# A change to a kernel

A Trainium2 kernel in raw Bass. Each change is traced through the code before it is run; then its result is given, and at the end why.

## The inputs

From the reference program:

~~~python
D_MODEL = 1024
BATCH = 1
SEQ = 256
DEPTH = 2
SC_GROUPS = 8
SC_WIDTH = 512
SC_WIDTH_CONV = 3
CF_GROUPS = 8
CF_WIDTH = 512
CF_WIDTH_CONV = 31
EV_IN = 3 * SC_WIDTH + 2 * CF_WIDTH
EV_OUT_IN = SC_WIDTH + CF_WIDTH
LRU_HEADS = 8
LRU_WIDTH = 512
LRU_BLOCK = LRU_WIDTH // LRU_HEADS
LRU_CONV = 4
LRU_C = 8.0
DIL_PATTERNS = ((128, 1), (512, 4), (2048, 16))
N_DIL_GROUPS = len(DIL_PATTERNS)
DIL_HEADS = 4
DIL_HEAD_DIM = 64
DIL_OUT = DIL_HEADS * DIL_HEAD_DIM
DIL_QKV = N_DIL_GROUPS * DIL_OUT
ATTN_BLOCK = 128
OD_IN = 2 * LRU_WIDTH + 3 * DIL_QKV
OD_OUT_IN = LRU_WIDTH + DIL_OUT
D_FF = 2816
FFN_CONV = 3
N_EVEN = (DEPTH + 1) // 2
N_ODD = DEPTH // 2
EPS = 1e-6
MIX_WIDTH = D_MODEL
POOL_WIDTH = MIX_WIDTH // 2
POOL_WINDOWS = (2, 4, 8, 16)
POOL_GROUPS = len(POOL_WINDOWS)
POOL_GC = POOL_WIDTH // POOL_GROUPS
N_HEADS = 4
QK_NOPE = 128
QK_ROPE = 64
V_HEAD = 128
QK_HEAD = QK_NOPE + QK_ROPE
MLA_WIDTH = N_HEADS * V_HEAD
Q_LORA = 384
KV_LORA = 256
Q_BLOCK = 128
def setup_inputs(seed=0):
    out = dict(first_inputs(seed))
    for name, value in second_inputs(seed + 1).items():
        if name != "x":
            out[name + "_2"] = value
    return out
def setup_inputs(seed=0):
    import zlib
    import numpy as np
    out = dict(_drawn_inputs(seed))
    spreads = {}
    factors = {'ev_cf_conv_b': 4.728,
     'ev_cf_ln_b': 8.0,
     'od_lru_conv_b': 3.863,
     'od_lru_ba': 32.679,
     'od_lru_bx': 8.0,
     'od_q_norm_g': 8.0,
     'od_k_norm_g': 8.0,
     'ffn_conv_b': 8.0,
     'ada_b_2': 6.86,
     'ffn1_norm_2': 8.0,
     'mix_norm_2': 6.043,
     'pool_scale_2': 6.293,
     'q_a_norm_2': 8.0,
     'kv_a_norm_2': 8.0,
     'ffn2_norm_2': 8.0}
    for name, (base, spread) in spreads.items():
        noise = np.random.default_rng([zlib.crc32(name.encode()), seed]).standard_normal(out[name].shape)
        drawn = base * np.exp(spread * noise) if base else spread * noise
        out[name] = __import__('jax').numpy.asarray(drawn.astype(out[name].dtype))
    for name, factor in factors.items():
        out[name] = (out[name] * factor).astype(out[name].dtype)
    return out
~~~

## The kernel

This version passes the check below. Parts that the changes do not touch are left out, as marked.

~~~python
from contextlib import ExitStack
import concourse.bass as bass
from concourse import mybir
F32 = mybir.dt.float32
F32R = mybir.dt.float32r
BF16 = mybir.dt.bfloat16
I32 = mybir.dt.int32
ALU = mybir.AluOpType
ACT = mybir.ActivationFunctionType
AX = mybir.AxisListType
P = 128
D = 1024
S = 256
KD = D // P
F = 2816
FB = 256
NFB = F // FB
# ... lines 18 to 24 left out
N_ADA = 18
# ... lines 26 to 80 left out
def const_layout():
    at = 0
# ... lines 83 to 87 left out
NCONST = const_layout()
NFIRST = 2 * P + 2
NSEL = 12 * 64
# ... lines 91 to 133 left out
class Steps:
    def __init__(self, eng, sem):
        self.eng, self.sem, self.n = eng, sem, 0
    def mark(self, ins):
        ins.then_inc(self.sem, 1)
        self.n += 1
        return self.n
    def wait(self, n):
        self.eng.wait_ge(self.sem, n)
    def link(self, ins):
        self.wait(self.mark(ins))
def stream():
    base, n = {}, 0
    for name, k in ([("ev_in", 10), ("ev_out", 4), ("ffn0", 33), ("od_in", 13), ("od_out", 4), ("ffn1", 33)]
                    + [(f"{s}{l}", k) for l in range(2) for s, k in
                       (("fa", 33), ("w_in", 5), ("q_b", 2), ("kv_b", 1), ("w_out", 4), ("fb", 33))]):
        base[name] = n
        n += k
    return base, n
U0, NUNITS = stream()
FFNS = ["ffn0", "ffn1", "fa0", "fb0", "fa1", "fb1"]
UNIT_SIZE = {}
for _l in range(2):
    UNIT_SIZE[U0[f"w_in{_l}"] + 2] = KD * 192
# ... lines 158 to 163 stand in the diff
OD_ORDER = list(range(13))
W_ORDER = [2, 3, 4, 0, 1]
FILL, _n = {}, 0
for _name, _k in ([("mix0", 4), ("y_ev", 4), ("ffn0", 4), ("mix1", 4), ("y_od", 3), ("ffn1", 4)]
                  + [(f"{_s}{_l}", _k) for _l in range(2) for _s, _k in
                     (("fa", 4), ("w", 4), ("cqn", 1), ("yw", 4), ("fb", 4))]):
# ... lines 170 to 172 left out
NORMS = ["mix0", "ffn0", "mix1", "ffn1", "fa0", "w0", "fb0", "fa1", "w1", "fb1", "final"]
# ... lines 174 to 177 left out
ADA_SUMS = {"ffn0": 4, "ffn1": 3, "fa0": 4, "fb0": 3, "fa1": 4}
ADA_GAP = {"od": 4, "fa0": 3, "w0": 4, "fa1": 3, "w1": 4}
AC_AT = {"ffn0": 0, "ffn1": 0, "fa0": 1536, "fb0": 0, "fa1": 1536}
ADA_FROM = dict(zip(ADA_GAP, ADA_SUMS))
# ... lines 182 to 198 left out
def build(nc, A, const, out):
    ctx = ExitStack()
    with ctx:
# ... lines 202 to 209 left out
        X = sb("X", [P, KD, S])
# ... lines 211 to 213 left out
        Z = sb("Z", [P, 6720])
        WK = sb("WK", [P, 4608])
# ... lines 216 to 225 left out
        AR = sb("AR", [P, D])
        PR = sb("PR", [P, (NPG - 1) * P + PG_ROWS[-1]])
        MOD = sb("MOD", [P, N_ADA * KD])
        CN = sb("CN", [P, NCONST])
        GM = sb("GM", [P, 6, KD])
        HG = sb("HG", [P, 4, KD])
        CA = sb("CA", [P, KD])
        SM = sb("SM", [P, 48])
# ... lines 234 to 236 left out
        RS = sb("RS", [P, 512])
# ... lines 238 to 240 left out
        PS = ctx.enter_context(nc.psum_tensor("PS", [P, 8, 512], F32))
        def bank(i, a=0, n=512, rows=slice(0, P)):
            return PS[rows, i, a:a + n]
        def banks(i, n):
            return PS[:, i:i + n, :].rearrange("p b c -> p (b c)")
        def cn(name, rows=P):
            a, n = CONST[name]
            return CN[0:rows, a:a + n]
        def pc(name, i=0, n=1):
            return PR[:, PCOL[name] + i:PCOL[name] + i + n]
# ... lines 251 to 259 left out
        mixn_in, const2_in, sel_in = sem("mixn_in"), sem("const2_in"), sem("sel_in")
# ... lines 261 to 286 left out
        fh_ready, fl_ready = sem("fh_ready"), sem("fl_ready")
        z_out = sem("z_out")
        o_done = sem("o_done")
        events = {}
        def ev(name):
            if name not in events:
# ... lines 293 to 299 stand in the diff
            for r, (b, heads) in enumerate(((0, (0, 1, 2, 3)), (1, (0, 1)), (1, (2, 3)))):
                nk = b + 1
                w = 3 * nk * P
                sc, va = [], []
                for i, h in enumerate(heads):
                    half = slice(64 * (h % 2), 64 * (h % 2) + 64)
# ... lines 306 to 313 stand in the diff
                            chain.append((v, (i * w) // P + g * nk + kb))
                    va.append((PS[half, 7, (h // 2) * P:(h // 2 + 1) * P], chain))
                sc.sort(key=lambda e: (e[0] // w) % 2)
                m = mask[:, :, P:2 * P] if b == 0 else mask
                out.append({"b": b, "heads": heads, "w": w, "s": 0, "ns": 3, "pt": 3, "o": 7, "scores": sc,
                            "values": va, "S": (r % 2) * 1536, "PT": 3072, "scale": 1.0,
                            "masks": [(0, 3 * nk * P, m)]})
            return out
        def latent_rounds():
            out = []
            for b in range(NB):
                nk = b + 1
                w = nk * P
                sc, va = [], []
                for h in range(QH):
                    half = slice(64 * (h % 2), 64 * (h % 2) + 64)
                    sc.append((h * w, [
                        (Z[:, ML["QN"] + h * S + b * P:][:, 0:P], Z[:, ML["KN"] + h * S:][:, 0:w]),
                        (Z[half, ML["QR"] + (h // 2) * S + b * P:ML["QR"] + (h // 2) * S + (b + 1) * P],
                         Z[half, ML["KR"]:ML["KR"] + w])]))
                    va.append((bank((0, 3)[b], h * P, P),
                               [(Z[:, ML["V"] + kb * 512 + h * P:][:, 0:P], h * nk + kb) for kb in range(nk)]))
                sc.sort(key=lambda e: (e[0] // w) % 2)
                out.append({"b": b, "heads": tuple(range(QH)), "w": w, "s": b, "ns": nk, "pt": 3 - 2 * b, "o": (0, 3)[b],
# ... lines 338 to 352 left out
        def _(sp):
# ... lines 354 to 374 left out
            def load_ffn(name, gate, up, down):
                n0 = U0[name]
                gate, up = (w.rearrange("(k p) n -> p k n", p=P) for w in (gate, up))
# ... lines 378 to 401 left out
            sp.dma_start(CN[:, NFIRST:], const[:, NFIRST:NCONST]).then_inc(const2_in, 16)
# ... lines 403 to 438 left out
        def _(pool):
# ... lines 440 to 447 left out
            def add_squares(name):
                v, sq = 4 * NORMS.index(name), cols(WK, 0, KD)
# ... lines 450 to 456 left out
                    for c in (2, 3):
                        pool.wait_ge(sq_ready, v + c + 1)
                        pool.tensor_tensor(sq[:, 2 * c, :], sq[:, 2 * c, :], sq[:, 2 * c + 1, :],
                                           ALU.add).then_inc(sq_sum, 1)
            for name in ("mix0", "ffn0", "mix1"):
                add_squares(name)
# ... lines 463 to 469 stand in the diff
            pool.dma_start(PW[:], A["pool_w_2"][1].rearrange("g c d -> c g d")).then_inc(aux_in[2], 16)
            for name in ("fb0", "fa1", "w1", "fb1", "final"):
                add_squares(name)
        @block.tensor
        def _(pe):
            mm = pe.matmul
            H, F = (HH, HL), (FH, FL)
            def raw_unit(n, dst, shift, first=None, between=None, narrow=P):
                w = weights(n, KD)
                rows = (P, narrow)
                width = RW if shift else S
                v = 4 * NORMS.index(first) if first else 0
                parts = (range(6), range(6, KD)) if first else (range(KD),)
                for part in parts:
                    for m in range(2):
                        for k in part:
                            if first and m == 0 and k % 2 == 0:
                                pe.wait_ge(hr_ready, v + k // 2 + 1)
                            for a in (0, 1):
                                mm(bank(dst + m, 0, width, slice(0, rows[m])), lhsT=w(a, k, m * P, rows[m]), rhs=XH[:, k, 0:width],
                                   start=k == 0 and a == 0, stop=False, skip_group_check=True)
                if first:
                    between()
                for part in parts:
                    for m in range(2):
                        for k in part:
                            if first and m == 0 and k % 2 == 0:
                                pe.wait_ge(lr_ready, v + k // 2 + 1)
                            last = mm(bank(dst + m, 0, S, slice(0, rows[m])), lhsT=w(0, k, m * P, rows[m]), rhs=XL[:, k, :],
                                      start=False, stop=k == KD - 1, skip_group_check=True)
                last.then_inc(w_used, 1)
            def product(dst, lhs, rhs, k_tiles, first=True, fill=None):
# ... lines 502 to 504 left out
                for i, (k, a, b) in enumerate(order):
                    if fill and k % 2 == 0 and a == 0:
                        pe.wait_ge((hh_ready, h_ready)[b], FILL[fill] + k // 2 + 1)
# ... lines 508 to 510 left out
            def paired(bk, lhs, k_tiles, fill=None):
                if fill:
                    for k in range(k_tiles):
                        if k % 2 == 0:
                            pe.wait_ge(hh_ready, FILL[fill] + k // 2 + 1)
# ... lines 516 to 518 left out
                    for k in range(k_tiles):
                        if k % 2 == 0:
                            pe.wait_ge(h_ready, FILL[fill] + k // 2 + 1)
# ... lines 522 to 529 left out
            def spin(n, bk=5):
                for _ in range(n):
                    mm(pairs(bank(bk), P), lhsT=ZB[:], rhs=over(ZB[:], 4), start=True, stop=True)
            def weights(n, k_tiles, off=0):
                pe.wait_ge(split_done, n + 1 + 6 * off)
                v = [w[:, n % SPL, 0:UNIT_SIZE.get(n, UNIT)].rearrange("p (k n) -> p k n", k=k_tiles)
                     for w in (wh, wl)]
                return lambda part, k, a, m: v[part][:, k, a:a + m]
            def ada_sum_rows(name, bk):
                n, at = ADA_GAP[name], AC_AT[ADA_FROM[name]]
                if ADA[name]:
                    pe.wait_ge(ada_out, ADA[name])
                pe.wait_ge(ada_sum, KD * (ADA[name] + n))
                for h in range(2):
                    for v in range(n):
                        last = mm(bank(bk + h, 0, 512, slice(0, 4)), lhsT=cn("pick")[:, 3 - v:7 - v],
                                  rhs=Z[:, at + v * D + 512 * h:at + v * D + 512 * h + 512], start=v == 0, stop=v == n - 1)
                last.then_inc(ada_rows, 1)
            def ada_turn(name, bk):
                pe.wait_ge(ada_taken, list(ADA_GAP).index(name) + 1)
                for t in range(KD):
                    last = pe.transpose(bank(bk, 4 * t, 4), AR[0:4, t * P:(t + 1) * P], cn("ident")[0:4, 0:4])
                last.then_inc(ada_used, 1)
            def norm(name):
                parts = (0, 4, 6) if name not in SUM_PARTS else (0, 4, 5, 6, 7)
                for i, t in enumerate(parts):
# ... lines 556 to 559 left out
                    last = mm(bank(7, 0, S), lhsT=cn("ones"), rhs=cols(WK, 0, KD)[:, t, :],
                              start=i == 0, stop=i == len(parts) - 1)
                last.then_inc(stat, 1)
            def project(n, bk, k_tiles=KD, fill=None, token=False, narrow=P):
                w = weights(n, k_tiles)
                for m in range(2):
                    if token:
                        last = product(bank(bk, m * S, S), lambda p, k: H[p][:, k, m * P:(m + 1) * P],
                                       lambda p, k: w(p, k, 0, 256), k_tiles)
                    else:
                        c = narrow if m else P
# ... lines 571 to 580 stand in the diff
                            last = mm(bank(bk, m * S, S), lhsT=w(a, k, m * P, P), rhs=H[b][:, k, :],
                                      start=m == 0 and k == 0 and i == 0, stop=False, skip_group_check=True)
                if second:
                    last.then_inc(w_used, 1)
            def ffn(f, name):
                n0, fb = U0[FFNS[f]], f * NFB
                shift = name not in ("ffn0", "ffn1")
                def wide(n, bk, off=0, fill=None):
                    w = weights(n, KD, off)
                    for m in range(2):
                        last = paired(bk + m, lambda p, k: w(p, k, m * P, P), KD, fill=None if m else fill)
                    last.then_inc(w_used, 1)
                def down(n, par, j, off=0, ends=False, begins=False):
                    w = weights(n, 2, off)
                    pe.wait_ge(fl_ready, j + (fb + 2))
                    rhs = lambda b, k: TF[b][:, k, :] if begins else F[b][par][:, k, :]
                    for m in range(KD):
                        for i, (k, a, b) in enumerate((k, a, b) for k in range(2) for a, b in ((0, 0), (0, 1), (1, 0))):
                            last = mm(bank(m // 2, (m % 2) * S, S), lhsT=w(a, k, m * P, P), rhs=rhs(b, k),
# ... lines 600 to 610 left out
                if name == "ffn1":
                    pe.wait_ge(ada_out, ADA["od"] + ADA_GAP["od"])
                pe.wait_ge(root, NORMS.index(name) + 1)
                raw_unit(n0 + 1, 6, shift)
                pe.wait_ge(g_sum, fb + 1)
                raw_unit(n0 + 2, 4, shift)
                pe.wait_ge(u_sum, fb + 1)
                raw_unit(n0 + 3, 6, shift)
                down(n0 + 4, 0, 0, begins=True)
                def block(j, b, off=0):
                    pe.wait_ge(g_sum, j + fb)
# ... lines 622 to 624 left out
                    pe.wait_ge(u_sum, j + fb)
# ... lines 626 to 631 left out
                if name in ADA_GAP:
                    pe.wait_ge(g_sum, fb + NFB)
# ... lines 634 to 673 left out
            pe.transpose(bank(4, 0, KD), AR[0:KD, 640:768], cn("ident")[0:KD, 0:KD]).then_inc(ev("mixn_turned"), 1)
# ... lines 675 to 718 left out
            project(U0["ev_out"] + 3, 3)
            ffn(0, "ffn0")
            def qk_stat(i):
                pe.wait_ge(z_out, 9 + 4 + i + 1)
                mm(bank(7, rows=slice(0, 12)), lhsT=cn("heads")[:, 10 - 2 * i:22 - 2 * i],
                   rhs=WK[:, (i % 2) * 512:(i % 2 + 1) * 512], start=i == 0, stop=i == 5).then_inc(ev("qk_stat"), 1)
            first_units(U0["od_in"], "mix1")
            for u in range(3, 13):
                pe.wait_ge(z_out, 9 + {3: 1, 4: 1, 5: 3, 6: 3}.get(u, u - 3))
                project(U0["od_in"] + u, (u - 3) % 4, fill="mix1" if u == 3 else None, token=u >= 10)
                if u == 3:
                    ada_sum_rows("od", 6)
                if u in (3, 4):
                    pe.wait_ge(aux_in[0], 16 * 16)
                    for t in (2 * u - 6, 2 * u - 5):
# ... lines 734 to 736 left out
                        mm(bank(4 + t % 2, 0, S), lhsT=PW[:, t, :], rhs=T[:, t, :], start=True, stop=True)
                        mm(bank(4 + t % 2, S, S), lhsT=PX[:, t, :], rhs=T[:, t, :], start=True,
                           stop=True).then_inc(ev("lru_gates"), 1)
                if u == 5:
                    ada_turn("od", 6)
                if 5 <= u <= 10:
                    qk_stat(u - 5)
                if u == 11:
                    pe.wait_ge(ev("lru_tanh"), 4)
                    pe.wait_ge(ada_out, ADA["od"] + ADA_GAP["od"])
                    pe.wait_ge(z_out, 20)
# ... lines 748 to 775 stand in the diff
                n0 = U0[f"w_in{l}"]
                raw_unit(n0, 5, True, first=f"w{l}", between=lambda: norm(f"w{l}"))
                raw_unit(n0 + 1, 0, True)
                raw_unit(n0 + 2, 2, True, narrow=64)
                for u in range(3, 5):
                    if u == 4:
                        pe.wait_ge(ev("mq_raw"), 3 * l + 1)
                    project(n0 + u, u + 1, fill=f"w{l}" if u == 3 else None)
                    if u == 3:
                        pe.wait_ge(ev("mq_sq"), 3 * l + 3)
                        for a, c, k in ((0, 0, 3), (3, S, 2)):
                            for t in range(k):
                                last = mm(bank(7, c, S), lhsT=cn("ones"), rhs=cols(WK, 0, 5)[:, a + t, :],
# ... lines 789 to 791 left out
                for i in range(2):
                    w = weights(U0[f"q_b{l}"] + i, 3)
# ... lines 794 to 802 left out
                w = weights(U0[f"kv_b{l}"], 2)
# ... lines 804 to 831 left out
                n0, fill = U0[f"w_out{l}"], f"yw{l}"
# ... lines 833 to 857 left out
        def _(act):
            A_ = act.activation
            act.dma_start(CN[:, 0:NFIRST], const[:, 0:NFIRST]).then_inc(const_in, 16)
            act.dma_start(AR[0:KD, 640:768], A["mix_norm_g"][0].rearrange("(t p) -> t p", p=P)).then_inc(mixn_in, 16)
            act.dma_start(RS[:, S:2 * S].bitcast(I32), A["positions_2"].to_broadcast([P, S])).then_inc(pos_in, 16)
# ... lines 863 to 871 left out
            def raw(name, c, gain, shift=None, after=None):
# ... lines 873 to 881 left out
                for i in {0: (0,), 1: (1,), 2: (), 3: (2, 3)}[c]:
                    A_(cols(WK, 0, KD)[:, 2 * i:2 * i + 2, :], X[:, 2 * i:2 * i + 2, :], ACT.Square).then_inc(sq_ready, 1)
            def ada_take(name, bk):
                act.wait_ge(ada_rows, list(ADA_GAP).index(name) + 1)
                A_(AR[0:4, :].rearrange("p (h c) -> p h c", h=2), PS[0:4, bk:bk + 2, :], ACT.Copy).then_inc(ada_taken, 1)
            def norm(name, shift=None, deferred=None):
# ... lines 888 to 892 left out
                def half(i):
# ... lines 894 to 902 left out
            def fill(chunks, ready):
                for c in chunks:
                    ready(c)
                    A_(HH[:, 2 * c:2 * c + 2, :], T[:, 2 * c:2 * c + 2, :], ACT.Copy).then_inc(hh_ready, 1)
            def out_units(n0, name, gain, shift=None):
                for u in range(4):
                    if u < 3:
                        hi(n0 + u + 3)
                    raw(name, u, gain, shift)
            def ffn(f, chain):
                n0, fb, conv = U0[FFNS[f]], f * NFB, f < 2
                def part(j, par, ng, nu, nd, off=0, mid=None):
                    C = WK[:, par * 512:(par + 1) * 512]
                    G = WK[:, 1024 + par * 512:1536 + par * 512]
                    E = WK[:, 2048 + par * 512:2560 + par * 512]
                    act.wait_ge(w_used, ng + 1 + 6 * off)
                    if not (isinstance(j, int) and j == 0):
                        act.wait_ge(f_ready, j + fb)
# ... lines 921 to 923 left out
                    if conv:
                        act.wait_ge(g_sum, j + (fb + 1))
# ... lines 926 to 932 left out
                    if conv:
                        act.wait_ge(g_tap, 4 * j + (4 * fb + 4))
                    else:
                        act.wait_ge(g_sum, j + (fb + 1))
# ... lines 937 to 944 left out
                    if not (isinstance(j, int) and j == 0):
                        act.wait_ge(fl_ready, j + fb)
                    if not start:
                        A_(pairs(G), PS[:, 6:8, S:], ACT.Copy).then_inc(u_copy, 1)
# ... lines 949 to 951 left out
                    act.wait_ge(f_ready, j + (fb + 2))
                    if isinstance(j, int) and j == 0:
                        A_(TF[0], pairs(G), ACT.Copy).then_inc(fh_ready, 1)
                    else:
                        A_(FP[par][:, 0:512], G, ACT.Copy).then_inc(fh_ready, 1)
# ... lines 957 to 994 left out
            first, second = norm("mix0")
            first()
            def diag(i):
# ... lines 998 to 1000 left out
                A_(DG[:, i % DIAGS, :], cn("ident"), ACT.Copy, scale=pc("cfw", 4 * k + t)).then_inc(ev("cf_diag"), 1)
            n0 = U0["ev_in"]
            for u in range(8):
# ... lines 1004 to 1023 left out
                if u == 5:
# ... lines 1025 to 1028 left out
                    A_(SM[:, 32:36], SM[:, 32:36], ACT.Exp, scale=-1.0).then_inc(ev("lam_exp"), 1)
# ... lines 1030 to 1038 left out
            def ready(c):
                if c < 2:
                    act.wait_ge(ev("y_sc"), 2 * c + 2)
                else:
                    act.wait_ge(ev("y_cf"), 2 * c - 2)
# ... lines 1044 to 1047 left out
            A_(CA[:], pc("c", 0, 8), ACT.Silu).then_inc(ev("silu_c"), 1)
            act.wait_ge(ev("ln_normed"), 1)
            for t in range(4):
                A_(T[:, 4 + t, :], cols(Z, EV["A"], 4)[:, t, :], ACT.Silu, scale=pc("lng", t),
                   bias=pc("lnb", t)).then_inc(ev("y_cf"), 1)
# ... lines 1053 to 1057 left out
            first, second = norm("mix1", deferred=U0["od_in"] + 2)
            n0 = U0["od_in"]
            def lru_tanh(t):
# ... lines 1061 to 1063 left out
                A_(WK[:, 1024 + t * S:1024 + (t + 1) * S], bank(b, S, S), ACT.Tanh, scale=0.5,
                   bias=SM[:, 4 + t:5 + t]).then_inc(ev("lru_tanh"), 1)
            def lru_decay(t):
                act.wait_ge(ev("lru_tanh"), t + 1)
                A_(T[:, 4 + t, :], T[:, 4 + t, :], ACT.Tanh, scale=SM[:, 8 + t:9 + t],
                   bias=SM[:, 8 + t:9 + t]).then_inc(ev("lru_decay"), 1)
            for u in range(13):
# ... lines 1071 to 1079 left out
                elif u < 4:
                    A_(Z[:, OD["G"] + 512 * (u - 2):][:, 0:512], b, ACT.Gelu_apprx_tanh).then_inc(z_out, 1)
                elif u < 10:
                    i = u - 4
                    if i == 0:
                        ada_take("od", 6)
                    A_(Z[:, OD["Q"] + 512 * i:][:, 0:512], b, ACT.Copy).then_inc(ev("qk_out"), 1)
# ... lines 1087 to 1089 left out
                else:
                    A_(cols(Z, OD["V"], 2, QKV)[:, :, 256 * (u - 10):256 * (u - 9)], pairs(b),
                       ACT.Copy).then_inc(z_out, 1)
                if u == 10:
                    act.wait_ge(ev("qk_stat"), 6)
                    A_(RT[0:12, :], bank(7, rows=slice(0, 12)), ACT.Sqrt, bias=cn("eps", 12)).then_inc(ev("qk_root"), 1)
# ... lines 1096 to 1105 left out
                    A_(WK[:, 2048:3072], T[:, 4:8, :].rearrange("p t s -> p (t s)"), ACT.Sqrt).then_inc(ev("lru_sqrt"), 1)
            rounds = dilated_rounds()
            exps, turned = softmax("dil", 0, rounds)
            def taken(r):
                rd = rounds[r]
                act.wait_ge(ev("dil_o"), r + 1)
                t = rd["heads"][0] // 2
# ... lines 1113 to 1118 stand in the diff
            taken(0)
            turned(1)
            exps(2)
# ... lines 1122 to 1133 stand in the diff
                m0 = 72 * l
                gain = lambda i: lambda t: GM[:, 3 * l + i, t:t + 1]
                for c in range(4):
                    if c == 2:
                        ada_take(f"fa{l}", 6)
                    raw(f"fa{l}", c, gain(0), 3 * l, after=U0[("ffn1", "fb0")[l]] + 33)
                ffn(2 + 2 * l, norm(f"fa{l}", shift=m0, deferred=U0[f"fa{l}"] + 2))
                for c in range(4):
                    raw(f"w{l}", c, gain(1), 3 * l + 1, after=U0[f"fa{l}"] + 33)
                first, second = norm(f"w{l}", shift=m0 + 24, deferred=U0[f"w_in{l}"] + 2)
                n0 = U0[f"w_in{l}"]
                for u in range(5):
                    act.wait_ge(w_used, n0 + u + 1)
                    b = bank(u + 1)
                    if u < 2:
# ... lines 1149 to 1155 left out
                        (first, second)[u]()
# ... lines 1157 to 1186 left out
                for b in range(NB):
                    A_(Z[:, ML["V"] + 512 * b:][:, 0:512], bank(5 + 2 * b), ACT.Copy).then_inc(ev("v_out"), 1)
# ... lines 1189 to 1195 left out
                def ready(c):
                    if c < 2:
                        act.wait_ge(ev("y_pool"), 4 * l + 2 * c + 2)
                    else:
                        act.wait_ge(ev("mla_taken"), 2 * l + 2)
# ... lines 1201 to 1219 left out
        def _(dve):
            own = Steps(dve, dv)
            tt, ts, stt = dve.tensor_tensor, dve.tensor_scalar, dve.scalar_tensor_tensor
            def lo(n, off=0):
                if n >= NUNITS:
                    return
                dve.wait_ge(hi_done, n + 1 + 6 * off)
                for dst, src in parts_of(n):
                    last = tt(dst(wl), src, dst(wh).bitcast(F32), ALU.subtract)
                last.then_inc(split_done, 1)
            def ada_read(name, bk=6):
                at, n = ADA[name], ADA_GAP[name]
                dve.wait_ge(ada_used, list(ADA_GAP).index(name) + 1)
                m = MOD[:, KD * at:KD * (at + n)].rearrange("p (v t) -> p v t", t=KD)
                tt(m, bank(bk, 0, 4 * KD).rearrange("p (t v) -> p v t", v=4)[:, 0:n, :], m, ALU.add).then_inc(ada_out, n)
            def raw_lo(name, c, gain):
                at = 4 * NORMS.index(name) + c + 1
                dve.wait_ge(hr_ready, at)
                dve.wait_ge(x_ready, at)
# ... lines 1239 to 1241 left out
            def norm(name, gain, shift=None, deferred=None, before=None):
# ... lines 1243 to 1256 left out
                def rest(c):
# ... lines 1258 to 1262 left out
                    else:
                        for t in (2 * c, 2 * c + 1):
                            last = stt(HL[:, t, :], T[:, t, :], MOD[:, shift + t:shift + t + 1],
# ... lines 1266 to 1271 left out
                def half(c):
# ... lines 1273 to 1276 left out
                return lambda: half(0), lambda: half(2)
            def fill(name, chunks, ready):
                for c in chunks:
                    ready(c)
                    dve.wait_ge(hh_ready, FILL[name] + c + 1)
                    tt(HL[:, 2 * c:2 * c + 2, :], T[:, 2 * c:2 * c + 2, :], HH[:, 2 * c:2 * c + 2, :].bitcast(F32),
                       ALU.subtract).then_inc(h_ready, 1)
            def residual(i, gate, bk):
                if gate is None:
                    x = X[:, 2 * i:2 * i + 2, :]
                    tt(x, pairs(bank(bk)), x, ALU.add).then_inc(x_ready, 1)
                    return
# ... lines 1289 to 1298 stand in the diff
                        lo(n0 + u + 3)
                    if u == 2:
                        raw_lo(name, 2, gain)
            def ada_step(at, at_z, off, k):
                step = KD * at + k
                dve.wait_ge(ada_in[k % ADA_RING], 16 * (step // ADA_RING + 1) + 16 * (KD // ADA_RING) * off)
# ... lines 1305 to 1307 left out
                else:
                    dve.wait_ge(ada_sum, KD * off + step)
                    ins = stt(total, w, CA[:, k:k + 1], total, ALU.mult, ALU.add)
                ins.then_inc(ada_sum, 1)
            def ffn(f, name, gain, gate=None, chain=None, at_end=None):
                n0, fb, conv = U0[FFNS[f]], f * NFB, f < 2
                fc = f * (NFB - 2) - 1
                sums = ADA_SUMS.get(FFNS[f], 0)
                def part(j, par, ng, nu, nd, off=0, ks=(), mid=None):
# ... lines 1317 to 1321 left out
                    G = WK[:, 1024 + par * 512:1024 + (par + 1) * 512]
                    E = WK[:, 2048 + par * 512:2560 + par * 512]
                    start = isinstance(j, int) and j < 2
                    if start:
                        dve.wait_ge(w_used, ng + 1)
                        ins = tt(pairs(E if conv else C), PS[:, 4:6, 0:S], over(RS[:, 0:S], 2), ALU.mult)
# ... lines 1328 to 1333 left out
                    if conv:
                        dve.wait_ge(g_first, j + (fb + 1))
                        for k in (1, 0):
                            d = 2 - k
                            for m in range(2):
                                w = PCOL[f"fcw{f}"] + k * 22 + m
                                if k == 0:
                                    dve.wait_ge(g_tap, 4 * j + (4 * fb + m + 1))
# ... lines 1342 to 1352 left out
                    else:
                        dve.wait_ge(u_copy, j + fc)
                        tt(pairs(G), PS[:, 6:8, 0:S], pairs(G), ALU.add).then_inc(u_sum, 1)
                    dve.wait_ge(g_act, j + (fb + 1))
                    dve.wait_ge(u_sum, j + (fb + 1))
# ... lines 1358 to 1362 left out
                    else:
                        tt(G, G, C, ALU.mult).then_inc(f_ready, 1)
# ... lines 1365 to 1368 left out
                    dve.wait_ge(fh_ready, j + (fb + 1))
                    if isinstance(j, int) and j == 0:
                        tt(TF[1], pairs(G), TF[0].bitcast(F32), ALU.subtract).then_inc(fl_ready, 1)
                    else:
                        tt(FP[par][:, 512:1024], G, FP[par][:, 0:512].bitcast(F32), ALU.subtract).then_inc(fl_ready, 1)
# ... lines 1374 to 1397 left out
            def attention(st, l, rounds):
                R = len(rounds)
                def masked(r):
                    rd = rounds[r]
                    n, w = len(rd["heads"]), rd["w"]
                    c = n * w
                    dve.wait_ge(ev(st + "_scores"), l * R + r + 1)
                    if r >= 2:
                        dve.wait_ge(ev(st + "_pt"), l * R + r - 1)
                    flat = banks(rd["s"], rd["ns"])[:, 0:c]
                    s = WK[:, rd["S"]:rd["S"] + c]
                    if st == "dil":
                        m = mask[:, :, P:2 * P] if rd["b"] == 0 else mask
                        kk = m.shape[2]
                        if rd["b"] == 0:
                            shape = lambda a: a.rearrange("p (h g k) -> p h g k", h=n, k=kk)
                            m = m.unsqueeze(1).to_broadcast([P, n, 3, kk])
                        else:
                            shape = lambda a: a.rearrange("p (h k) -> p h k", h=n)
                            m = cn("mask").unsqueeze(1).to_broadcast([P, n, 3 * kk])
                        ins = tt(shape(s), shape(flat), m, ALU.add)
                    else:
                        m = cn("cmask")[:, 2 * P - w:2 * P].unsqueeze(1).to_broadcast([P, n, w])
                        ins = tt(pairs(s, w), pairs(flat, w), m, ALU.add)
                    ins.then_inc(ev(st + "_masked"), 1)
                    dve.wait_ge(ev(st + "_masked"), l * R + r + 1)
                    c = 16 + 16 * (r % 2)
                    own.link(dve.tensor_reduce(SM[:, c:c + n], pairs(s, w), AX.X, ALU.max))
                    ts(SM[:, c + 4:c + 4 + n], SM[:, c:c + n], -rd["scale"], None, ALU.mult).then_inc(ev(st + "_max"), 1)
                def exps(r):
                    return sum(len(x["heads"]) for x in rounds) * l + sum(len(x["heads"]) for x in rounds[:r + 1])
                def probs(r):
                    rd = rounds[r]
                    n, w = len(rd["heads"]), rd["w"]
                    dve.wait_ge(ev(st + "_exp"), exps(r))
                    c = 16 + 16 * (r % 2)
                    own.link(dve.reciprocal(SM[:, c + 12:c + 12 + n], SM[:, c + 8:c + 8 + n]))
                    for i in range(n):
                        s = WK[:, rd["S"] + i * w:rd["S"] + (i + 1) * w]
                        last = ts(s, s, SM[:, c + 12 + i:c + 13 + i], None, ALU.mult)
                    last.then_inc(ev(st + "_probs"), 1)
                return masked, probs
            dve.memset(SM[:, 15:16], 0.0).then_inc(f_ready, 1)
            dve.memset(SM[:, 14:15], 0.0).then_inc(fl_ready, 1)
# ... lines 1442 to 1461 left out
            dve.tensor_copy(G0[:], bank(4, 0, KD)).then_inc(ev("mixn_out"), 1)
            for i in range(4):
                dve.wait_ge(ev("x_turned"), i + 1)
                dve.tensor_copy(X[:, 2 * i:2 * i + 2, :], pairs(bank(i))).then_inc(x_ready, 1)
# ... lines 1466 to 1470 left out
            first, second = norm("mix0", mixn0, before=1, deferred=2)
# ... lines 1472 to 1483 left out
            V = cols(Z, EV["V"], 4)
            own.mark(dve.memset(U[:, :, 0:30], 0.0))
            padded = own.mark(dve.memset(cols(Z, EV["P"], 4, 2 + S)[:, :, 0:2], 0.0))
            for u, dst in enumerate((Z[:, EV["A"]:EV["A"] + 512], WK[:, 0:512], Z[:, EV["A"] + 512:EV["A"] + 1024])):
                dve.wait_ge(w_used, n0 + u + 1)
                b = (0, 4, 2)[u]
                tt(pairs(dst), PS[:, b:b + 2, 0:S], over(RS[:, 0:S], 2), ALU.mult).then_inc(z_out, 1)
# ... lines 1491 to 1518 left out
            stt(e, lam, -1.0, lam, ALU.mult, ALU.max).then_inc(ev("lam_abs"), 1)
            def lru_cols():
# ... lines 1521 to 1532 left out
                ts(SM[:, 8:12], p, 2.0, None, ALU.mult).then_inc(ev("lru_cols"), 1)
# ... lines 1534 to 1556 left out
            for k in range(3):
                for t in range(4):
# ... lines 1559 to 1561 left out
                    else:
                        own.wait(marks[4 * (k - 1) + t])
                        marks.append(own.mark(stt(C[:, t, :], SP_[:, t, k:k + S], w, C[:, t, :], ALU.mult, ALU.add)))
# ... lines 1565 to 1568 left out
            for i in range(2):
                v = V[:, 2 * i:2 * i + 2, :]
# ... lines 1571 to 1573 left out
            stt(Dv, over(bank(7, 0, S), 4), -1.0 / CF, V, ALU.mult, ALU.add).then_inc(ev("ln_diff"), 1)
            def ready(c):
                if c < 2:
                    dve.wait_ge(ev("y_sc"), 2 * c + 2)
                else:
                    dve.wait_ge(ev("y_cf"), 2 * c - 2)
            fill("y_ev", (0, 1), ready)
            dve.wait_ge(ev("ln_diff"), 1)
            dve.wait_ge(ev("ln_root"), 1)
            own.link(dve.reciprocal(RS[:, 0:S], RT[:, 0:S]))
            tt(Dv, Dv, over(RS[:, 0:S], 4), ALU.mult).then_inc(ev("ln_normed"), 1)
            fill("y_ev", (2, 3), ready)
            ffnn0, mixn1, ffnn1 = lambda t: pc("ffnn0", t), lambda t: pc("mixn1", t), lambda t: pc("ffnn1", t)
            out_units(U0["ev_out"], "ffn0", ffnn0)
            chain = norm("ffn0", ffnn0, deferred=U0["ffn0"] + 2)
            dve.wait_ge(ev("silu_c"), 1)
            ffn(0, "mix1", mixn1, chain=chain)
# ... lines 1591 to 1596 stand in the diff
                dve.wait_ge(w_used, n0 + u + 1)
                b = (0, 4, 2)[u]
                tt(dst, PS[:, b:b + 2, 0:S], over(RS[:, 0:S], 2), ALU.mult).then_inc(z_out, 1)
                if u == 0:
                    first()
                    lo(n0 + 3)
                if u == 1:
                    second()
            lo(n0 + 4)
# ... lines 1606 to 1608 left out
            for k in range(4):
                for t in range(4):
                    w = pc("lcw", 4 * k + t)
                    if k == 0:
                        ins = ts(T[:, t, :], XP[:, t, 0:S], w, pc("lcb", t), ALU.mult, ALU.add)
                    else:
                        own.wait(marks[4 * (k - 1) + t])
                        ins = stt(T[:, t, :], XP[:, t, k:k + S], w, T[:, t, :], ALU.mult, ALU.add)
                    if k == 3:
                        ins.then_inc(ev("lru_xc"), 1)
                    else:
                        marks.append(own.mark(ins))
                if k == 1:
                    lo(n0 + 5)
            lo(n0 + 6)
            lo(n0 + 7)
            TP, XC = T[:, 4:8, :].rearrange("p t s -> p (t s)"), T[:, 0:4, :].rearrange("p t s -> p (t s)")
            TI, SQ, Q = WK[:, 1024:2048], WK[:, 2048:3072], WK[:, 3072:4096]
            lo(n0 + 8)
            dve.wait_ge(ev("lru_decay"), 4)
            own.link(ts(Q, TP, 1.0, None, ALU.add))
            own.link(dve.reciprocal(Q, Q))
            dve.wait_ge(ev("lru_xc"), 4)
            lo(n0 + 9)
            own.mark(stt(TI, TI, 1.0, XC, ALU.add, ALU.mult))
            dve.wait_ge(ev("lru_sqrt"), 1)
            own.link(tt(SQ, SQ, Q, ALU.mult))
            lo(n0 + 10)
            own.mark(tt(TI, TI, SQ, ALU.mult))
            own.link(ts(TP, Q, 2.0, -1.0, ALU.mult, ALU.add))
            lo(n0 + 11)
            for t in range(4):
                c = slice(t * S, (t + 1) * S)
                own.mark(dve.tensor_tensor_scan(SQ[:, c], TP[:, c], TI[:, c], 0.0, ALU.mult, ALU.add))
            lo(n0 + 12)
            dve.wait_ge(z_out, 13)
            own.wait(own.n)
            for t in range(4):
                tt(T[:, t, :], SQ[:, t * S:(t + 1) * S], cols(Z, OD["G"], 4)[:, t, :], ALU.mult).then_inc(ev("y_lru"), 1)
            ada_read("od")
            dve.wait_ge(ada_out, ADA["od"] + ADA_GAP["od"])
            gain_cols(0, 0)
            half_cols(0, 0)
            shift_cols(0, 0)
            shift_cols(0, 1)
            dve.wait_ge(ev("qk_root"), 1)
            dve.reciprocal(RS[0:12, :], RT[0:12, :]).then_inc(ev("qk_r"), 1)
            lo(n0 + 13)
# ... lines 1657 to 1680 stand in the diff
                m0 = 72 * l
                gain = lambda i: lambda t: GM[:, 3 * l + i, t:t + 1]
                half = lambda i: lambda t: HG[:, 2 * l + i, t:t + 1]
                chain = norm(f"fa{l}", gain(0), shift=m0, deferred=U0[f"fa{l}"] + 2, before=U0[f"fa{l}"] + 1)
                def at_end():
                    ada_read(f"fa{l}", 4)
# ... lines 1687 to 1691 left out
                ffn(2 + 2 * l, f"w{l}", gain(1), half(0), chain, at_end)
                first, second = norm(f"w{l}", gain(1), shift=m0 + 24, deferred=U0[f"w_in{l}"] + 2, before=U0[f"w_in{l}"] + 1)
                n0 = U0[f"w_in{l}"]
                for u in range(3):
                    dve.wait_ge(w_used, n0 + u + 1)
                    b = (5, 0, 2)[u]
                    if u < 2:
                        tt(pairs(Z[:, ML["C"] + 512 * u:][:, 0:512]), PS[:, b:b + 2, 0:S], over(RS[:, 0:S], 2), ALU.mult)
                        dve.tensor_reduce(BI[:, 2 * u:2 * u + 2], PS[:, b:b + 2, S:RW], AX.X, ALU.add).then_inc(ev("mq_raw"), 1)
                    else:
                        tt(Z[:, ML["C"] + 1024:][:, 0:S], bank(2, 0, S), RS[:, 0:S], ALU.mult)
                        tt(Z[0:64, ML["KX"]:ML["KX"] + S], PS[0:64, 3, 0:S], RS[0:64, 0:S], ALU.mult)
                        dve.tensor_reduce(BI[:, 4:5], bank(2, S, 2), AX.X, ALU.add)
                        dve.tensor_reduce(BI[0:64, 5:6], PS[0:64, 3, S:RW], AX.X, ALU.add).then_inc(ev("mq_raw"), 1)
                    if u == 0:
                        first()
                        lo(n0 + 3)
# ... lines 1709 to 1717 left out
                for t in range(5):
                    c, g = (0, pc(f"qa{l}", t)) if t < 3 else (S, pc(f"kva{l}", t - 3))
                    stt(ZC[:, t, :], ZC[:, t, :], g, RS[:, c:c + S], ALU.mult, ALU.mult).then_inc(ev("mq_normed"), 1)
# ... lines 1721 to 1754 left out
                own.mark(tt(pairs(t2), pairs(bank(6)), over(SIN[:], 2), ALU.mult))
                own.mark(tt(pairs(QR), pairs(QR), over(COS[:], 2), ALU.mult))
                own.mark(tt(WK[:, 512:768], bank(0, S, S), SIN[:], ALU.mult))
                own.link(tt(KR, bank(0, 0, S), COS[:], ALU.mult))
                own.mark(tt(QR, QR, t2, ALU.add))
# ... lines 1760 to 1762 left out
                lo(n0 + 10)
                dve.wait_ge(ev("pool_full"), l + 1)
                for g in range(4):
                    last = ts(T[:, g, :], bank(1 + g // 2, (g % 2) * S, S), pc(f"ps{l}", g), None, ALU.mult)
                    last.then_inc(ev("y_pool"), 1)
                rounds = latent_rounds()
                masked, probs = attention("mla", l, rounds)
                def ready(c):
                    if c < 2:
                        dve.wait_ge(ev("y_pool"), 4 * l + 2 * c + 2)
                    else:
                        dve.wait_ge(ev("mla_taken"), 2 * l + 2)
                masked(0)
                fill(f"yw{l}", (0, 1), ready)
                probs(0)
# ... lines 1778 to 1784 stand in the diff
                else:
                    ffn(5, "final", None, half(1), chain)
            norm("final", lambda t: pc("fin", t))
INS = ["x", "mix_norm_g", "ffn_norm_g", "ev_w_in", "ev_sc_conv_w", "ev_cf_conv_w", "ev_cf_conv_b", "ev_cf_ln_g",
       "ev_cf_ln_b", "ev_w_out", "od_w_in", "od_lru_conv_w", "od_lru_conv_b", "od_lru_wa", "od_lru_ba",
       "od_lru_wx", "od_lru_bx", "od_lru_lam", "od_q_norm_g", "od_k_norm_g", "od_w_out", "ffn_w_gate",
# ... lines 1791 to 1808 left out
~~~

## The check

Each version is built for the chip and then run in the instruction-level simulator with its race detector on. The run must end, and the outputs must be finite and agree with the reference within bounds. A version can fail by a data race, a semaphore race, a deadlock, NaN or inf, wrong values, a read of memory that it has not written, or a refusal by the build. The simulator fills memory that was never written with NaN and refuses most reads of bytes that still belong to an earlier tile. The race detector takes semaphore waits and drains, with what follows from them, as order. Queue order serves between TensorE's matmuls and transposes, except in the row-tile case below; on another engine it does not order a compute instruction's write after an earlier compute instruction's read, whatever the distance. It also counts as data races, when nothing orders them, two engines on one PSUM bank and 32-partition quadrant, reads included; two matmuls from different row tiles of one tiling mode into one bank and quadrant; and two Pool instructions in which different Q7 cores both read or both write the same 16 partitions, the cores being counted from each operand's start partition. A wait on an engine's compute instruction covers its earlier compute instructions. Most reads of SBUF or PSUM bytes last written under another tensor's name are refused, padding included.

## Change 1, to the kernel above

~~~diff
--- before.py
+++ after.py
@@ -158,6 +158,7 @@
     UNIT_SIZE[U0[f"q_b{_l}"]] = UNIT_SIZE[U0[f"q_b{_l}"] + 1] = 3 * 384
 for _i in range(4):
     UNIT_SIZE[U0["od_out"] + _i] = 6 * 256
+OD_OUT_BANK = [6, 0, 1, 2]
 QK_BANK = [4, 5, 6, 2, 7, 3]
 EV_ORDER = [6, 8, 7, 9, 0, 1, 2, 3, 4, 5]
 EV_BANK = {3: 0, 4: 1, 5: 6, 6: 4, 7: 5, 8: 2, 9: 3}
@@ -293,7 +294,7 @@
                 events[name] = sem("ev_" + name)
             return events[name]
         EV = {"U": 0, "V": 1144, "A": 2168, "B": 3192, "C": 4216, "P": 5240}
-        OD = {"Q": 0, "K": 1536, "V": 3072, "X": 4608, "G": 5644}
+        OD = {"Q": 0, "K": 1536, "V": 3072, "X": 4608, "G": 5644, "QO": 4608}
         ML = {"C": 0, "KX": 1280, "QN": 1536, "QR": 2560, "KN": 3072, "KR": 4096, "V": 4352, "U": 5632}
         def dilated_rounds():
             out = []
@@ -306,8 +307,8 @@
                     chain = []
                     for g in range(3):
                         c = (2 * g + h // 2) * S
-                        q = Z[half, OD["Q"] + c + b * P:OD["Q"] + c + (b + 1) * P]
-                        k = Z[half, OD["K"] + c:OD["K"] + c + nk * P]
+                        q = Z[:, OD[("Q", "QO")[h % 2]] + c + b * P:][:, 0:P]
+                        k = Z[:, OD["K"] + c:OD["K"] + c + nk * P]
                         sc.append((i * w + g * nk * P, [(q, k)]))
                         for kb in range(nk):
                             v = Z[:, OD["V"] + kb * QKV + (4 * g + h) * 64:][:, 0:64]
@@ -463,7 +464,12 @@
             pool.wait_ge(ev("lru_gates"), 4)
             pool.dma_start(PW[:], A["pool_w_2"][0].rearrange("g c d -> c g d")).then_inc(aux_in[1], 16)
             pool.wait_ge(ada_used, 1)
-            pool.dma_start(AR[0:12, 0:NSEL], const[0:12, NCONST:NCONST + NSEL]).then_inc(sel_in, 16)
+            pool.dma_start(AR[:, 0:NSEL], const[:, NCONST:NCONST + NSEL]).then_inc(sel_in, 16)
+            pool.wait_ge(ev("y_lru"), 4)
+            pool.memset(Z[0:64, OD["QO"]:OD["QO"] + 1536], 0.0).then_inc(ev("q_zero"), 1)
+            for i in range(3):
+                pool.wait_ge(ev("qk_odd"), i + 1)
+                pool.memset(Z[64:P, OD["Q"] + 512 * i:][:, 0:512], 0.0).then_inc(ev("q_zero"), 1)
             for name in ("ffn1", "fa0", "w0"):
                 add_squares(name)
             pool.wait_ge(ev("pool_full"), 1)
@@ -571,10 +577,10 @@
                         last = product(bank(bk, m * S, S, slice(0, c)), lambda p, k: w(p, k, m * P, c),
                                        lambda p, k: H[p][:, k, :], k_tiles, fill=None if m else fill)
                 last.then_inc(w_used, 1)
-            def half_unit(n, bk, fill, second):
-                w = weights(n, KD)
+            def half_unit(n, bk, fill, second, k_tiles=KD):
+                w = weights(n, k_tiles)
                 for m in range(2):
-                    for k in range(4 * second, 4 * second + 4):
+                    for k in range(4 * second, min(4 * second + 4, k_tiles)):
                         if m == 0 and k % 2 == 0:
                             pe.wait_ge(h_ready, FILL[fill] + k // 2 + 1)
                         for i, (a, b) in enumerate(((0, 0), (0, 1), (1, 0))):
@@ -748,28 +754,30 @@
                     pe.wait_ge(sel_in, 16)
                     pe.wait_ge(ev("qk_r"), 1)
                     for i, b in enumerate(QK_BANK):
-                        mm(bank(b), lhsT=AR[0:12, i * P:(i + 1) * P], rhs=RS[0:12, :], start=True,
+                        mm(bank(b), lhsT=AR[:, i * P:(i + 1) * P], rhs=RS[:], start=True,
                            stop=True).then_inc(ev("qk_wide"), 1)
             rounds = dilated_rounds()
             scores, turn, values = attend("dil", 0, rounds)
             pe.wait_ge(ev("qk_n"), 6)
+            pe.wait_ge(ev("q_zero"), 4)
             pe.wait_ge(z_out, 22)
+            od = U0["od_out"]
             scores(0)
-            spin(5, 6)
+            half_unit(od, 6, "y_od", False, 6)
             scores(1)
             turn(0)
             scores(2)
-            spin(4, 6)
             values(0)
-            spin(3, 6)
+            spin(3, 2)
             turn(1)
-            spin(4, 6)
+            spin(4, 2)
             values(1)
             turn(2)
-            spin(4, 6)
+            spin(4, 2)
             values(2)
-            for u in range(4):
-                project(U0["od_out"] + u, u, k_tiles=6, fill="y_od" if u == 0 else None)
+            half_unit(od, 6, "y_od", True, 6)
+            for u in range(1, 4):
+                project(od + u, OD_OUT_BANK[u], k_tiles=6)
             ffn(1, "ffn1")
             for l in range(2):
                 ffn(2 + 2 * l, f"fa{l}")
@@ -1113,6 +1121,12 @@
                 n = len(rd["heads"]) // 2
                 A_(T[:, 4 + t:4 + t + n, rd["b"] * P:(rd["b"] + 1) * P],
                    PS[:, 7, t * P:(t + n) * P].rearrange("p (t s) -> p t s", s=P), ACT.Copy).then_inc(ev("dil_taken"), 1)
+            def ready(c):
+                if c < 2:
+                    act.wait_ge(ev("y_lru"), 2 * c + 2)
+                else:
+                    act.wait_ge(ev("dil_taken"), 3)
+            fill((0, 1), ready)
             exps(0)
             turned(0)
             exps(1)
@@ -1122,12 +1136,7 @@
             taken(1)
             turned(2)
             taken(2)
-            def ready(c):
-                if c < 2:
-                    act.wait_ge(ev("y_lru"), 2 * c + 2)
-                else:
-                    act.wait_ge(ev("dil_taken"), 3)
-            fill(range(3), ready)
+            fill((2,), ready)
             out_units(U0["od_out"], "ffn1", lambda t: pc("ffnn1", t))
             ffn(1, norm("ffn1", deferred=U0["ffn1"] + 2))
             for l in range(2):
@@ -1289,10 +1298,10 @@
                 for t in (2 * i, 2 * i + 1):
                     last = stt(X[:, t, :], bank(bk, (t % 2) * S, S), gate(t), X[:, t, :], ALU.mult, ALU.add)
                 last.then_inc(x_ready, 1)
-            def out_units(n0, name, gain, gate=None, first=0):
+            def out_units(n0, name, gain, gate=None, at=range(4)):
                 for u in range(4):
                     dve.wait_ge(w_used, n0 + u + 1)
-                    residual(u, gate, first + u)
+                    residual(u, gate, at[u])
                     if 0 < u < 3:
                         raw_lo(name, u - 1, gain)
                     if u < 3:
@@ -1591,6 +1600,7 @@
             first, second = norm("mix1", mixn1, deferred=U0["od_in"] + 2, before=U0["od_in"] + 1)
             n0 = U0["od_in"]
             XP = cols(Z, OD["X"], 4, 3 + S)
+            own.mark(dve.memset(RS[:, S:2 * S], 0.0))
             own.mark(dve.memset(XP[:, :, 0:3], 0.0))
             dsts = XP[:, 0:2, 3:], XP[:, 2:4, 3:], pairs(Z[:, OD["G"]:OD["G"] + 512])
             for u, dst in enumerate(dsts):
@@ -1657,24 +1667,31 @@
             for i, b in enumerate(QK_BANK):
                 dve.wait_ge(ev("qk_wide"), i + 1)
                 z = Z[:, OD["Q"] + 512 * i:][:, 0:512]
-                stt(z, z, SM[:, 12:13] if i < 3 else pc("kng"), bank(b), ALU.mult, ALU.mult).then_inc(ev("qk_n"), 1)
+                if i < 3:
+                    stt(Z[64:P, OD["QO"] + 512 * i:][:, 0:512], z[64:P], SM[64:P, 12:13], bank(b, rows=slice(64, P)),
+                        ALU.mult, ALU.mult).then_inc(ev("qk_odd"), 1)
+                    stt(z[0:64], z[0:64], SM[0:64, 12:13], bank(b, rows=slice(0, 64)),
+                        ALU.mult, ALU.mult).then_inc(ev("qk_n"), 1)
+                else:
+                    stt(z, z, pc("kng"), bank(b), ALU.mult, ALU.mult).then_inc(ev("qk_n"), 1)
             lo(n0 + 14)
             rounds = dilated_rounds()
             masked, probs = attention("dil", 0, rounds)
-            masked(0)
-            lo(n0 + 15)
-            probs(0)
-            masked(1)
-            probs(1)
-            masked(2)
-            probs(2)
             def ready(c):
                 if c < 2:
                     dve.wait_ge(ev("y_lru"), 2 * c + 2)
                 else:
                     dve.wait_ge(ev("dil_taken"), 3)
-            fill("y_od", range(3), ready)
-            out_units(U0["od_out"], "ffn1", ffnn1)
+            fill("y_od", (0, 1), ready)
+            masked(0)
+            probs(0)
+            masked(1)
+            probs(1)
+            lo(n0 + 15)
+            masked(2)
+            probs(2)
+            fill("y_od", (2,), ready)
+            out_units(U0["od_out"], "ffn1", ffnn1, at=OD_OUT_BANK)
             chain = norm("ffn1", ffnn1, deferred=U0["ffn1"] + 2)
             ffn(1, "fa0", lambda t: GM[:, 0, t:t + 1], chain=chain)
             for l in range(2):
@@ -1778,7 +1795,7 @@
                 masked(1)
                 probs(1)
                 fill(f"yw{l}", (2, 3), ready)
-                out_units(U0[f"w_out{l}"], f"fb{l}", gain(2), lambda t: MOD[:, m0 + 40 + t:m0 + 41 + t], first=4)
+                out_units(U0[f"w_out{l}"], f"fb{l}", gain(2), lambda t: MOD[:, m0 + 40 + t:m0 + 41 + t], at=range(4, 8))
                 chain = norm(f"fb{l}", gain(2), shift=m0 + 48, deferred=U0[f"fb{l}"] + 2)
                 if l == 0:
                     ffn(3, "fa1", lambda t: GM[:, 3, t:t + 1], half(1), chain)
~~~

### Trace

1. The diff in order.
- `OD_OUT_BANK = [6, 0, 1, 2]` is a new bank list.
- `OD["QO"]` = 4608 is a new area in Z, laid over X and G.
- Dilated scores now use all 128 partitions. Odd heads read `QO`, even heads read `Q`.
- Pool: the selector DMA fills all rows of AR. Four Z memsets are added, with `q_zero`, `qk_odd` and `y_lru`.
- `half_unit` takes `k_tiles`.
- PE: `qk_wide` contracts over 128 rows of AR and RS. There is a wait on `q_zero` 4. Unit 0 of od_out is split into two halves in bank 6. The spins move from bank 6 to bank 2.
- ACT: fill chunks 0 and 1 move ahead of `exps(0)`.
- DVE: `out_units` takes `at`; RS[:, 256:512] gets a memset; the q normalisation is split by partition half; fills and `lo(n0 + 15)` are reordered; the latent call uses `at=range(4, 8)`.

2. Space and shape of `QO`. It spans 4608 to 6144, inside Z's 6720. X spans 4608 to 5644 and G 5644 to 6668. The largest score offset is c = (4+1)·256 = 1280, plus b·P + 128 = 256, giving 1536, which fits.

For h = 1, rows 0:64 of `QO` are zero and rows 64:128 hold q, so K's even rows contribute nothing. For h = 0, Q's rows 64:128 are zeroed. The product is the old one.

3. Is `QO` still read as X or G when it is overwritten? Pool does `pool.wait_ge(ev("y_lru"), 4)`. The fourth `y_lru` is DVE's last read of G, and it covers the earlier reads of X.

DVE itself writes `Z[64:P, QO]` after those reads, and queue order on DVE does not serve here. The chain is: `qk_r` is incremented by DVE after `y_lru`; PE waits `qk_r` 1 before the wide matmuls; DVE waits `qk_wide` i+1. Ordered.

4. Pool memset of Q's upper half against DVE. `qk_odd` is incremented by the `stt` that reads `z[64:P]`. Pool waits `qk_odd` i+1 before zeroing that 512-column piece, and the other `stt` touches only `z[0:64]`. PE waits `qk_n` 6 (3 + 3) and `q_zero` 4 (1 + 3). The counts match.

Operands of the split `stt` start at 64 on all sides in the one that reads `z[64:P]` (output, `z`, SM and the PSUM rows), and at 0 in the other. They have one SBUF tensor input and one PSUM input, which the Trainium skill's PSUM page allows.

Could Pool starve? Its waits hang on `ada_used` 1, `y_lru` and `qk_odd`, and none of these needs a later Pool instruction.

5. The wide matmul reads `RS[:]` and `AR[:, ...]`. RS rows 12 and up hold the norm's reciprocals in columns 0:256, and the new memset fills 256:512. Both come from DVE before `qk_r`, so they are finite. AR rows 12 and up come from the DMA under `sel_in` 16. Whether `const` holds zeros there lies in the omitted host lines. Whether an omitted reader still needs RS[:, 256:512] at that memset cannot be seen either.

6. Early fills. ACT's `fill((0, 1), ready)` writes HH[:, 0:4] while PE might still read HH for od_in. Its place is after the od_in loop, where unit 12's copy takes finished PE output; the wait itself is in omitted lines. DVE's fill waits `hh_ready`, so it follows ACT. T[:, 0:4] is ready by `y_lru` 2 and 4. `half_unit` waits `h_ready` FILL+1 and FILL+2, both given before `masked(0)`, so there is no cycle.

7. `half_unit` in bank 6. The first half has k = 0..3, with start only at m = 0, k = 0, i = 0. That clears the whole bank's bits, so m = 1 overwrites first and then adds. The second half has k = 4, 5, no start, and increments `w_used`. The sum must stay open in bank 6 from `scores(0)` until after `values(2)`. That is why the spins left bank 6. DVE's earlier read of bank 6 (i = 2 in `QK_BANK`) is covered by `qk_n` 6.

8. Where do the spins go now? Banks in the dilated rounds: every round has `"s": 0, "ns": 3`, `"pt": 3`, `"o": 7`. Round 0: 4 heads × 384 = 1536 columns. Rounds 1 and 2: 2 heads × 768 = 1536 columns. Each therefore fills banks 0, 1 and 2 completely. The transposes use banks from 3 (12 blocks of 128, banks 3 to 5), and values use 7.

`spin(n, 2)` issues matmuls into `pairs(bank(bk), P)` with `start=True`: all 512 columns of bank 2, all partitions.

9. Is bank 2 free at the first `spin(3, 2)`? PE's order is `scores(2)`, `values(0)`, `spin(3, 2)`, `turn(1)`. So round 2's scores are in bank 2 when the spin comes, and their reader is DVE's `masked(2)`: `flat = banks(rd["s"], rd["ns"])[:, 0:c]` after `dil_scores` 3. `spin` itself contains no wait.

Could `values(0)` imply that `masked(2)` is finished? Its body is omitted, but its data are the round 0 transposes, which ACT's `turned(0)` supplies. On ACT that precedes `exps(1)`. On DVE, `probs(1)` waits for `dil_exp` of round 1, and only then come `lo(n0 + 15)` and `masked(2)`. So what `values(0)` needs is available well before `masked(2)` can begin. No printed line makes PE wait for `dil_masked` 3 there.

10. The next spin, `spin(4, 2)` after `turn(1)`: `turn(1)` needs `probs(1)`, and DVE runs `masked(2)` only after that, so this one is also unordered against the read. The third, after `turn(2)`, follows `probs(2)` and hence `masked(2)`; it is ordered.

The effect of the first two: PE writes zeros into bank 2 while or before DVE reads it. The PSUM page says PE write and DVE read on one bank and quadrant must be guarded by a semaphore. Nothing does so here. Head 3's last 512 score columns in round 2 would also be lost.

11. Remaining places. `project(od + u, OD_OUT_BANK[u])` uses banks 0 to 2 after `values(2)`, and DVE reads the same list. `at=range(4, 8)` equals the old `first=4`. `at[u]` with the default `range(4)` is as before. `lo(n0 + 15)` still precedes the od_out units 1 to 3.

12. Weighing. The Z, AR, RS and fill changes close, apart from the omitted lines named. The spins in bank 2 do not: two of them overwrite round 2's scores with no order against `masked(2)`. Wrong values would follow from the same fault, but an unordered PSUM write and read is what the race detector should meet first. The forecast is a data race on PSUM bank 2.

Verdict before the run: it fails with a data race (chance of passing: 6 in 100).

### Result

The version failed with a data race.

~~~text
PsumBankConflict: PSUM bank conflict (core 0): PE WRITE(PS) and the earlier DVE READ(PS) both use PSUM bank 2, partitions 0-31, and nothing orders them: the earlier instruction is DVE instruction #475 and engine PE is only synchronized with DVE instructions through #468.
Prior Instruction I-11245 : DVE TensorTensor wait:S[ev_dil_pt]>=1 out=[dt.float32@WK_set:[[4608, 128], [1, 1536]]] in=[dt.float32@PS_set:[[4096, 128], [1, 1536]], dt.float32@CN_set+258:[[1759, 128], [0, 2], [1, 768]]] op=AluOpType.add  update:S[ev_dil_masked]++1
Current Instruction I-3429 :  PE Matmult out=[dt.float32@PS_set+1024:[[4096, 128], [1, 512]]] in=[dt.bfloat16@ZB_set:[[128, 128], [0, 4], [1, 128]], dt.bfloat16@ZB_set:[[128, 128], [1, 128]]] start_tensor_calc=True stop_tensor_calc=True tile_size=(128, 128) tile_position=(0, 0) 
~~~

## Trying a fix

Step 9 found it, with step 10: DVE #475, waiting `ev_dil_pt` >= 1, is `masked(2)` reading banks 0 to 2; I-3429 is a bank 2 spin from ZB. PE knows DVE only through #468. A repair needs one `dil_masked` 3 wait before `spin(3, 2)`, covering all three spins.

~~~diff
--- before.py
+++ after.py
@@ -769,4 +769,5 @@
             scores(2)
             values(0)
+            pe.wait_ge(ev("dil_masked"), 3)
             spin(3, 2)
             turn(1)
~~~

The third `dil_masked` increment comes from round 2's read itself, so no spin can precede or overlap it. Before it DVE needs round 1's exponentials and `lo(n0 + 15)`, and `dil_pt` 1; none should need `turn(1)`, so a cycle is unlikely. The semaphore gets only three increments. Bank 6 stays reserved for the open sum. What remains is values: AR's zero rows and the RS memset rest on left-out lines. Chance of passing: 80 in 100.

The patched version passed the check.

The pass confirms that the wait orders the spins after `masked(2)` and closes no cycle; the patched version was not run on a chip. It cures the fault and keeps the change, but gives up the overlap of `turn(1)` with the PSUM read of `masked(2)`. "A repair needs one `dil_masked` 3 wait" is too strong: dropping the first two spins, whose products nothing reads, would also remove the fault. "None should need `turn(1)`" guessed at left-out lines. The AR and RS hunks were not tested alone.

## Why change 1 failed

The rule comes from the message and the Trainium skill's PSUM page: two engines on one bank and quadrant need a semaphore between them. Before the change the spins used bank 6, outside the scores, so they needed no order against that read.

By that page a colliding read on a chip mostly returns wrong data with status 1004; a spin that lands earlier overwrites the scores.

The trace in hindsight. The forecast was right. Steps 8 and 9 decided it, and the recount holds: head 3 occupies columns 768 to 1535 and bank 2 is 1024 to 1535, its last 512.

Step 10 names two orders, a write during the read or before it. The message lists the DVE read as the earlier instruction, so for the reported pair the scores had already been read; the missing order was still the fault.

Steps 9 and 10 rested partly on the left-out bodies of `turn` and `values`. The message settles that no hidden wait orders the reported spin after `masked(2)`. Steps 5 and 6 left doubts on the constant rows, RS and HH. The patched version changes none of those lines and passed in the simulator, so they do not fail the check.

To carry over. When filler matmuls move to another PSUM bank, list every tensor that spans that bank at each filler's place in the PE order, and find the waits that order another engine's last access to it before the filler's write and its next access after that write.
